# A change to a kernel

A Trainium2 kernel in Tile for eight cores. Each change is traced through the code before it is run; then its result is given, and at the end why.

## The inputs

From the reference program:

~~~python
D_MODEL = 1024
BATCH = 1
SEQ = 512
DEPTH = 2
MIX_WIDTH = D_MODEL
A_HEADS = 6
A_QK_DIM = 32
A_V_DIM = 2 * A_QK_DIM
A_WIDTH = A_HEADS * A_V_DIM
POOL_WINDOWS = (2, 4, 8, 16)
POOL_GROUP_DIM = 64
POOL_GROUPS = len(POOL_WINDOWS)
POOL_WIDTH = POOL_GROUPS * POOL_GROUP_DIM
C_HEADS = 6
C_KV_GROUPS = 2
C_HEADS_PER_GROUP = C_HEADS // C_KV_GROUPS
C_HEAD_DIM = 64
C_WIDTH = C_HEADS * C_HEAD_DIM
C_KV_WIDTH = C_KV_GROUPS * C_HEAD_DIM
CMP_BLOCK = 32
CMP_STRIDE = 16
SEL_BLOCK = 64
N_SEL = 16
WINDOW = 512
N_BRANCH = 3
FORCED_SCORE = 1.0e4
D_FF = 4 * D_MODEL
ROPE_THETA = 10000.0
LN_EPS = 1e-5
RMS_EPS = 1e-6
ALPHA = (2 * DEPTH) ** 0.25
BETA = (8 * DEPTH) ** -0.25
Q_BLOCK = 128
NSA_Q_BLOCK = 64
N_IN = sum(IN_SPLITS)
kernel_name = "hymba_diffattn_pool_nsa_deepnorm"
_drawn_inputs = setup_float32
def setup_float32(seed: int = 0) -> dict:
    key = jax.random.key(0)
    ks = jax.random.split(key, 22)
    def nrm(k, shape, s):
        return jax.random.normal(k, shape, jnp.float32) * s
    return {
        'x': nrm(ks[0], (BATCH, SEQ, D_MODEL), 1.0),
        'w_in': nrm(ks[1], (DEPTH, D_MODEL, N_IN), D_MODEL ** -0.5),
        'lam_q1': nrm(ks[2], (DEPTH, A_QK_DIM), 0.1),
        'lam_k1': nrm(ks[3], (DEPTH, A_QK_DIM), 0.1),
        'lam_q2': nrm(ks[4], (DEPTH, A_QK_DIM), 0.1),
        'lam_k2': nrm(ks[5], (DEPTH, A_QK_DIM), 0.1),
        'subln_g': 1.0 + nrm(ks[6], (DEPTH, A_V_DIM), 0.02),
        'w_pool': nrm(ks[7], (DEPTH, POOL_GROUPS, POOL_GROUP_DIM, POOL_GROUP_DIM), POOL_GROUP_DIM ** -0.5),
        'pool_scale': 1.0 + nrm(ks[8], (DEPTH, POOL_WIDTH), 0.1),
        'cmp_pe_k': nrm(ks[9], (DEPTH, CMP_BLOCK, C_HEAD_DIM), 0.1),
        'cmp_pe_v': nrm(ks[10], (DEPTH, CMP_BLOCK, C_HEAD_DIM), 0.1),
        'w_cmp_k': nrm(ks[11], (DEPTH, CMP_BLOCK, C_HEAD_DIM, C_HEAD_DIM), (CMP_BLOCK * C_HEAD_DIM) ** -0.5),
        'w_cmp_v': nrm(ks[12], (DEPTH, CMP_BLOCK, C_HEAD_DIM, C_HEAD_DIM), (CMP_BLOCK * C_HEAD_DIM) ** -0.5),
        'w_out': nrm(ks[13], (DEPTH, MIX_WIDTH, D_MODEL), BETA * MIX_WIDTH ** -0.5),
        'ln1_g': 1.0 + nrm(ks[14], (DEPTH, D_MODEL), 0.02),
        'ln1_b': nrm(ks[15], (DEPTH, D_MODEL), 0.02),
        'w_up': nrm(ks[16], (DEPTH, D_MODEL, D_FF), D_MODEL ** -0.5),
        'w_down': nrm(ks[17], (DEPTH, D_FF, D_MODEL), BETA * D_FF ** -0.5),
        'ln2_g': 1.0 + nrm(ks[18], (DEPTH, D_MODEL), 0.02),
        'ln2_b': nrm(ks[19], (DEPTH, D_MODEL), 0.02),
    }
def setup_float32(seed=0):
    import zlib
    import numpy as np
    out = dict(_drawn_inputs(seed))
    spreads = {}
    factors = {'lam_q1': 2.785,
     'lam_k1': 3.65,
     'lam_q2': 4.552,
     'subln_g': 8.0,
     'pool_scale': 2.735,
     'cmp_pe_k': 8.0,
     'cmp_pe_v': 3.469}
    for name, (base, spread) in spreads.items():
        noise = np.random.default_rng([zlib.crc32(name.encode()), seed]).standard_normal(out[name].shape)
        drawn = base * np.exp(spread * noise) if base else spread * noise
        out[name] = __import__('jax').numpy.asarray(drawn.astype(out[name].dtype))
    for name, factor in factors.items():
        out[name] = (out[name] * factor).astype(out[name].dtype)
    return out
def setup_inputs():
    return {k: jnp.asarray(v).astype(jnp.bfloat16) for k, v in setup_float32(0).items()}
~~~

## The kernel

This version passes the check below.

~~~python
import math
import ml_dtypes
import numpy as np
from concourse import mybir
import concourse.bass as bass
BF = mybir.dt.bfloat16
F32 = mybir.dt.float32
AF = mybir.ActivationFunctionType
OP = mybir.AluOpType
AX = mybir.AxisListType
T = 512
D = 1024
DEPTH = 2
ALPHA = (2 * DEPTH) ** 0.25
LN_EPS = 1e-5
RMS_EPS = 1e-6
NEG = -1e30
BIG = 3.0e38
GROUPS = [list(range(8))]
def input_shard_spec():
    eight = ("core_a", "core_b", "hbm")
    return {
        "w_up": (None, None, eight),
        "w_down": (None, eight, None),
    }
class InOrder:
    def __init__(self, tc, eng):
        self._tc, self._eng = tc, eng
    def __getattr__(self, name):
        fn = getattr(self._eng, name)
        def call(*a, **k):
            ins = fn(*a, **k)
            self._tc.keep_in_program_order(ins)
            return ins
        return call
class Packer:
    def __init__(self):
        self.parts, self.off, self.w = [], {}, 0
    def add(self, name, arr):
        arr = np.asarray(arr, np.float32)
        arr = arr.reshape(arr.shape[0], arr.shape[1], -1) if arr.ndim > 2 else arr
        self.off[name] = (self.w, arr.shape[-1])
        self.parts.append(arr)
        self.w += arr.shape[-1]
    def array(self):
        return np.concatenate(self.parts, axis=-1)
def per_core_tables():
    pk = Packer()
    c = np.arange(8)[:, None, None]
    i = (np.arange(128) % 64)[None, :, None]
    tq = 8 * i + c
    low = (np.arange(128) < 64)[None, :, None]
    def tab(dim):
        inv = 1.0 / (10000.0 ** (np.arange(0, dim, 2, dtype=np.float64) / dim))
        ang = tq * inv[None, None, :]
        return np.cos(ang), np.sin(ang)
    ca, sa = tab(32)
    cc, sc = tab(64)
    cos = np.where(low, np.concatenate([ca] * 4, -1), np.concatenate([cc] * 2, -1))
    sin = np.where(low, np.concatenate([-sa, sa, -sa, sa], -1), np.concatenate([-sc, sc], -1))
    qs = np.where(low, 32.0 ** -0.5, 64.0 ** -0.5)
    pk.add("cosk", cos)
    pk.add("sink", sin)
    pk.add("cosq", cos * qs)
    pk.add("sinq", sin * qs)
    r = np.arange(8)[:, None]
    def mask(tqq, n):
        tk = (8 * np.arange(n)[None, :] + r).reshape(1, 1, 8 * n)
        return np.where(tk <= tqq, 0.0, NEG)
    q32 = (np.arange(128) % 32)[None, :, None]
    pk.add("mLo", mask(8 * q32 + c, 32))
    pk.add("mHi", mask(8 * (q32 + 32) + c, 64))
    pk.add("mC", mask(tq, 64))
    n = np.arange(32)[None, None, :]
    okc = (16 * n + 31 <= tq) & (n < 31)
    pk.add("mCmp", np.where(okc, 0.0, NEG))
    pk.add("okr", (tq >= 31).astype(np.float32))
    p = np.arange(128)
    pr, pj = p // 16, p % 16
    M = np.zeros((8, 128, 4, 4, 64), np.float32)
    inv = np.zeros((8, 128, 2, 64), np.float32)
    q = np.arange(64)
    for cc_ in range(8):
        tqq = 8 * q + cc_
        for g, w in enumerate((2, 4, 8, 16)):
            cnt = np.minimum(tqq + 1, w)
            for kt in range(4):
                tkk = 8 * (16 * kt + pj) + pr
                inw = (tkk[:, None] <= tqq[None, :]) & (tkk[:, None] > tqq[None, :] - w)
                M[cc_, :, kt, g, :] = inw - cnt[None, :] * (tkk[:, None] == tqq[None, :])
            inv[cc_, (g % 2) * 64:(g % 2) * 64 + 64, g // 2, :] = 1.0 / cnt[None, :]
    pk.add("M", M.reshape(8, 128, -1))
    return pk.array().astype(ml_dtypes.bfloat16), pk.off, inv.reshape(8, 128, 128)
def const_tables():
    pk = Packer()
    p = np.arange(128)
    pk.add("ident", np.eye(128, dtype=np.float32))
    pk.add("mA", (p[:, None] // 32 == np.arange(4)[None, :]).astype(np.float32))
    hh, qq = p // 64, p % 32
    col = np.arange(64)
    pk.add("eyeA", ((hh[:, None] == col[None, :] // 32) & (qq[:, None] == col[None, :] % 32)).astype(np.float32))
    pk.add("bones", (p[:, None] // 64 == p[None, :] // 64).astype(np.float32) / 64.0)
    tt, aa = np.arange(64) // 16, np.arange(64) % 16
    sel = (p[:, None, None] % 16 == aa[None, None, :]) & (tt[None, None, :] == np.arange(4)[None, :, None])
    pk.add("sel", sel.astype(np.float32).reshape(128, 256))
    pair = (p[:, None] % 64 == p[None, :] % 64).astype(np.float32) / 1024.0
    return pk.array().astype(ml_dtypes.bfloat16), pk.off, pair
def kernel(tc, ins, outs):
    nc = tc.nc
    out = outs[0]
    V, A, G, PE, SP = (InOrder(tc, e) for e in (nc.vector, nc.scalar, nc.gpsimd, nc.tensor, nc.sync))
    pcb, pco, invt = per_core_tables()
    cb, co, pairt = const_tables()
    pc_d = nc.inline_tensor(pcb, name="pc_tab")
    inv_d = nc.inline_tensor(np.ascontiguousarray(invt, np.float32), name="inv_tab")
    cb_d = nc.inline_tensor(cb, name="const_tab")
    pair_d = nc.inline_tensor(np.ascontiguousarray(pairt, np.float32), name="pair_tab")
    nc.scalar.preload_act_table_set("natural_log_exp_and_others")
    pid = nc.sync.partition_id()
    with tc.sbuf_pool(name="sb", bufs=1) as sb, tc.sbuf_pool(name="wk", bufs=1) as wk, \
            tc.psum_pool(name="ps", bufs=1) as psp:
        cnt = [0]
        def S(shape, dt=BF, name=None):
            return sb.tile(shape, dt, name=name)
        BUFS = {"hr": 2, "xT": 2, "zb": 2, "Pt": 7, "PTC": 4, "PTA": 3, "Dg": 5, "rq": 4, "sm": 4, "rcp": 4}
        def W(shape, dt=BF, tag="w"):
            cnt[0] += 1
            return wk.tile(shape, dt, name=f"{tag}{cnt[0]}", tag=tag, bufs=BUFS.get(tag, 1))
        def P(nm, tag="S", dt=F32):
            cnt[0] += 1
            return psp.tile([128, 512 if dt == F32 else 1024], dt, name=f"P{nm}_{cnt[0]}", tag=f"b{tag}", bufs={"S": 3, "T": 3, "O": 2}[tag])
        xb = S([128, 512], name="xb")
        xv = ins["x"][0].rearrange("(i r) (n c) -> r n i c", r=8, n=2)
        for n in range(2):
            SP.dma_start(out=xb[64 * n:64 * n + 64, :], in_=xv[bass.ds(pid, 1), n].rearrange("o i c -> (o i) c"))
        ct = S([128, cb.shape[1]], name="ct")
        A.dma_start(out=ct[:], in_=cb_d[:, :])
        wT0 = S([128, 2, 8, 160], name="wT0")
        for h in range(2):
            v = ins["w_in"][0][:, 1280 * h:1280 * h + 1280].rearrange("(k p) (s c) -> s p k c", p=128, s=8)
            SP.dma_start(out=wT0[:, h], in_=v[bass.ds(pid, 1)].rearrange("o p k c -> (o p) k c"))
        wg = S([128, 2, 8, 18], name="wg")
        for l in range(DEPTH):
            A.dma_start(out=wg[:, l], in_=ins["w_in"][l].rearrange("(k p) c -> p k c", p=128)[:, :, 2560:2578])
        pct = S([128, pcb.shape[2]], name="pct")
        def C(name):
            o, w = co[name]
            return ct[:, o:o + w]
        def PC(name):
            o, w = pco[name]
            return pct[:, o:o + w]
        ident = C("ident")
        lamt = S([128, 4, 2, 32], name="lamt")
        prow = S([16, 64], name="prow")
        qrow = S([16, 128], name="qrow")
        wc = S([128, 2, 2, 4, 64], name="wc")
        invc = S([128, 2, 64], F32, name="invc")
        pairM = S([128, 128], F32, name="pairM")
        wpool = S([128, 2, 2, 64], name="wp")
        lamp = S([128, 2, 2, 32], F32, name="lamp")
        lamc = S([128, 2], F32, name="lamc")
        G.memset(qrow[:], 0.0)
        def small_loads():
            gated(pct[0:1, 0:1], pct[:], pc_d[bass.ds(pid, 1)].rearrange("o p f -> (o p) f"), xT[0:1, 0, 0:1])
            for kv, (pn, wn) in enumerate((("cmp_pe_k", "w_cmp_k"), ("cmp_pe_v", "w_cmp_v"))):
                wsrc = ins[wn][:, :, :, :].rearrange("l (a c) d e -> c d (l a) e", c=8)
                psrc = ins[pn][:, :, :].rearrange("l (a c) d -> c (l a) d", c=8)
                SP.dma_start(out=wc[0:64, kv].rearrange("p l a e -> p (l a) e"), in_=wsrc[bass.ds(pid, 1)].rearrange("o d a e -> (o d) a e"))
                SP.dma_start(out=prow[8 * kv:8 * kv + 8, :], in_=psrc[bass.ds(pid, 1)].rearrange("o a d -> (o a) d"))
            for kv in range(2):
                G.tensor_copy(wc[64:128, kv].rearrange("p l a e -> p (l a e)"), wc[0:64, kv].rearrange("p l a e -> p (l a e)"))
        def more_loads():
            SP.dma_start(out=qrow[0:2, 0:64], in_=ins["subln_g"][:, :])
            SP.dma_start(out=qrow[2:6, :], in_=ins["pool_scale"][:, :].rearrange("l (a p) -> (l a) p", p=128))
            for k, nm in enumerate(("lam_q1", "lam_k1", "lam_q2", "lam_k2")):
                SP.dma_start(out=lamt[:, k].rearrange("p a b -> p (a b)"), in_=ins[nm][:, :].flatten().partition_broadcast(128))
            for l in range(DEPTH):
                for gp in range(2):
                    SP.dma_start(out=wpool[64 * gp:64 * gp + 64, l], in_=ins["w_pool"][l].rearrange("(a g) c d -> g c a d", g=2)[gp])
            SP.dma_start(out=pairM[:], in_=pair_d[:, :])
            SP.dma_start(out=invc[:].rearrange("p a b -> p (a b)"), in_=inv_d[bass.ds(pid, 1)].rearrange("o p f -> (o p) f"))
        wout = [S([128, 8, 1024], name="wout")] * 2
        wup = [S([128, 8, 512], name="wup")] * 2
        wdn = [S([128, 4, 1024], name="wdn")] * 2
        lnp = S([128, 2, 4, 512], name="lnp")
        w1 = {nm: S([128, 2, 8, n], name=f"win{nm}") for nm, n in (("a", 512), ("b", 384), ("c", 384))}
        def gated(cell, o_ap, i_ap, gate):
            G.tensor_copy(cell, gate)
            SP.dma_start(out=o_ap, in_=i_ap)
        def load_wout(l, gate, part=None):
            w = ins["w_out"][l]
            for k0, k1 in (((0, 2),), ((2, 5),), ((0, 2), (2, 5)))[2 if part is None else part]:
                gated(wout[l][0:1, k0, 0:1], wout[l][:, k0:k1, :], w[128 * k0:128 * k1, :].rearrange("(k p) c -> p k c", p=128), gate)
            for g in range(0 if part == 0 else 2):
                r0 = 640 + 192 * g
                gated(wout[l][64 * g:64 * g + 1, 5, 0:1], wout[l][64 * g:64 * g + 64, 5:8, :], w[r0:r0 + 192, :].rearrange("(j e) c -> e j c", e=64), gate)
        def load_ffn(l, gate, which=("up", "down")):
            for kk in range(2 if "up" in which else 0):
                gated(wup[l][0:1, 4 * kk, 0:1], wup[l][:, 4 * kk:4 * kk + 4], ins["w_up"][l].rearrange("(k p) c -> p k c", p=128)[:, 4 * kk:4 * kk + 4], gate)
            for kk in range(2 if "down" in which else 0):
                gated(wdn[l][0:1, 2 * kk, 0:1], wdn[l][:, 2 * kk:2 * kk + 2], ins["w_down"][l].rearrange("(k p) c -> p k c", p=128)[:, 2 * kk:2 * kk + 2], gate)
        def load_ln(l):
            for k, nm in enumerate(("ln1_g", "ln1_b", "ln2_g", "ln2_b")):
                v = ins[nm][l].rearrange("(n c) -> n c", n=2)
                for n in range(2):
                    SP.dma_start(out=lnp[64 * n:64 * n + 64, l, k, :], in_=v[n].partition_broadcast(64))
        def load_win1(nm, gate, hs=(0, 1)):
            src = ins["w_in"][1].rearrange("(k p) c -> p k c", p=128)
            pieces = {"a": ((0, 0, 384, 896), (1, 0, 2048, 2560)), "b": ((0, 0, 0, 384), (1, 0, 1408, 1792)),
                      "c": ((0, 0, 896, 1280), (1, 0, 1280, 1408), (1, 128, 1792, 2048))}[nm]
            for h, o, a, b in pieces:
                if h not in hs:
                    continue
                gated(w1[nm][0:1, h, 0, o:o + 1], w1[nm][:, h, :, o:o + b - a], src[:, :, a:b], gate)
        VS = [S([128, 512], name=f"VS{l}") for l in range(DEPTH)]
        t1k = S([128, 384], name="t1k")
        t2k = S([128, 384], name="t2k")
        qC = S([128, 3, 2, 64], name="qC")
        kcp = S([128, 2, 32], F32, name="kcp")
        epsl = S([128, 2], F32, name="epsl")
        V.memset(epsl[:, 0:1], LN_EPS)
        V.memset(epsl[:, 1:2], RMS_EPS)
        G.memset(t1k[64:128, 256:384], 0.0)
        G.memset(t2k[64:128, 256:384], 0.0)
        G.memset(qC[:], 0.0)
        G.memset(kcp[:], 0.0)
        PJ = S([128, 8, 160], name="PJ")
        KT = S([128, 8, 5, 64], name="KT")
        VL = S([128, 4, 512], name="VL")
        VH = S([128, 4, 384], name="VH")
        KC = S([128, 8, 64], F32, name="KC")
        XA = S([128, 8, 8, 64], name="XA")
        RC = [S([128, 4, 512], name=f"RC{n}") for n in range(2)]
        FIN = XA[:].rearrange("p r k i -> p r (k i)")
        shared = [t[:] for t in (PJ, KT, VL, VH, KC, XA, *RC)]
        def transpose_x(zb, dst):
            pt = P("pt", "T", BF)
            for j in range(4):
                PE.transpose(pt[:, 128 * j:128 * j + 128], zb[:, 128 * j:128 * j + 128], ident)
            V.tensor_copy(dst[:].rearrange("p (n j) i -> p j n i", n=2), pt[:, 0:512].rearrange("p (j n i) -> p j n i", j=4, n=2))
        def keep_warm(n, src, tag="T"):
            wb = P("wb", tag)
            for _ in range(n):
                PE.matmul(wb[:], lhsT=src[:, 0:128], rhs=src, start=True, stop=True)
        def flat(t):
            return t[:].rearrange("p k i -> p (k i)")
        xres = xb
        xT = W([128, 8, 64], tag="xT")
        transpose_x(xb, xT)
        def rope_mul(src, lo, hd, cos, sin, t1, t2, e1, e2):
            b, n = src.shape[1], src.shape[2]
            h2 = hd // 2
            def v4(ap, h):
                return ap.rearrange("p b (h e) -> p b h e", e=h)
            e1.tensor_tensor(v4(t1, 64), v4(src, 64), cos[lo:lo + 64, 0:64].unsqueeze(1).unsqueeze(1).to_broadcast([64, b, n // 64, 64]), OP.mult)
            s5 = src.rearrange("p b (h t e) -> p b h t e", t=2, e=h2)
            d5 = t2.rearrange("p b (h t e) -> p b h t e", t=2, e=h2)
            for t in range(2):
                sb_ = sin[lo:lo + 64, t * h2:(t + 1) * h2].unsqueeze(1).unsqueeze(1).to_broadcast([64, b, n // hd, h2])
                e2.tensor_tensor(d5[:, :, :, t, :], s5[:, :, :, 1 - t, :], sb_, OP.mult)
        def layernorm(acc, res, l, which):
            g, b = lnp[:, l, 2 * which, :], lnp[:, l, 2 * which + 1, :]
            t = W([128, 512], F32, tag="lnt")
            st = W([128, 2, 2], F32, tag="lnst")
            jk = W([128, 512], BF, tag="lnjk")
            for h in range(2):
                c = slice(256 * h, 256 * h + 256)
                V.scalar_tensor_tensor(t[:, c], res[:, c], ALPHA, acc[:, c], OP.mult, OP.add, accum_out=st[:, h, 0:1])
                A.activation(jk[:, c], t[:, c], AF.Square, accum_out=st[:, h, 1:2])
            pm = P("pm", "T")
            for h in range(2):
                PE.matmul(pm[:, 0:2], lhsT=pairM[:], rhs=st[:, h, :], start=(h == 0), stop=(h == 1))
            keep_warm(5, jk[:])
            ms = W([128, 1], F32, tag="lnms")
            V.tensor_copy(ms[:], pm[:, 0:1])
            nv = W([128, 1], F32, tag="lnnv")
            V.scalar_tensor_tensor(nv[:], ms[:], ms[:], pm[:, 1:2], OP.mult, OP.subtract)
            rs = W([128, 1], F32, tag="lnrs")
            A.activation(rs[:], nv[:], AF.Ln, scale=-1.0, bias=epsl[:, 0:1])
            A.activation(rs[:], rs[:], AF.Exp, scale=-0.5)
            y = W([128, 512], BF, tag="lny")
            V.scalar_tensor_tensor(y[:], t[:], ms[:], g, OP.subtract, OP.mult)
            y2 = W([128, 512], BF, tag="lny2")
            zb = W([128, 512], BF, tag="zb")
            ca, cb_ = slice(0, 256), slice(256, 512)
            A.activation(y2[:, cb_], y[:, cb_], AF.Copy, scale=rs[:])
            V.scalar_tensor_tensor(zb[:, ca], y[:, ca], rs[:], b[:, ca], OP.mult, OP.add)
            V.tensor_tensor(zb[:, cb_], y2[:, cb_], b[:, cb_], OP.add)
            return zb
        with tc.collective(replica_groups=GROUPS, shared_outs=shared, sems=24) as cc:
            sem = iter(cc.sems)
            def send(*parts):
                s = next(sem)
                inc, dsts = 0, []
                for dst, src, pat in parts:
                    inc += cc.remote_dma_broadcast_einops(dst, src, remote_sem=s, **pat)
                    dsts.append(dst)
                cc.wait_inc(s, inc, acquire=dsts)
            def gather_x():
                for n in range(2):
                    send((XA[:, :, 4 * n:4 * n + 4, :], xT[:, 4 * n:4 * n + 4, :], dict(repeat="R p k i -> S p R k i")))
            gather_x()
            keep_warm(8, flat(xT))
            small_loads()
            load_wout(0, xT[0:1, 0, 0:1], 0)
            more_loads()
            def gate_matmul(l):
                pg = P("pg", "T")
                for k in range(8):
                    for g in range(2):
                        PE.matmul(pg[64 * g:64 * g + 64, 0:9], lhsT=xT[:, k, :], rhs=wg[:, l, k, 9 * g:9 * g + 9], start=(k == 0), stop=(k == 7))
                ge = W([128, 9], F32, tag="ge")
                V.tensor_scalar(ge[:], pg[:, 0:9], -1.0, 80.0, OP.mult, OP.min)
                A.activation(ge[:], ge[:], AF.Exp)
                V.tensor_scalar(ge[:], ge[:], 1.0, None, OP.add)
                gates = W([128, 3, 3], F32, tag="gates")
                V.reciprocal(gates[:].rearrange("p j r -> p (j r)"), ge[:])
                V.tensor_tensor(gates[:, :, 0], gates[:, :, 0], PC("okr").to_broadcast([128, 3]), OP.mult)
                return gates
            pjs = W([128, 8, 160], tag="pjs")
            pjb = [P("pj") for _ in range(3)]
            for n in range(2):
                for r in range(8):
                    b, o = r // 3, 160 * (r % 3)
                    for k in range(4 * n, 4 * n + 4):
                        for h in range(2):
                            PE.matmul(pjb[b][64 * h:64 * h + 64, o:o + 160], lhsT=XA[:, r, k, :], rhs=wT0[:, h, k, :],
                                      start=(r % 3 == 0 and k == 0), stop=(r in (2, 5, 7) and k == 7))
                    if n == 1 and r in (2, 5, 7):
                        dst = pjs[:, 3 * b:r + 1, :].rearrange("p r c -> p (r c)")
                        (A.copy if b != 1 else V.tensor_copy)(dst, pjb[b][:, 0:160 * (r % 3 + 1)])
            send((PJ[:], pjs[:], dict(rearrange="R p S f -> S p R f")))
            gates = gate_matmul(0)
            ptp = P("ptp", "T", BF)
            PE.transpose(ptp[0:64, 0:16], prow[:], ident[0:16, 0:16])
            prT = S([128, 16], name="prT")
            for h in range(2):
                V.tensor_copy(prT[64 * h:64 * h + 64, :], ptp[0:64, 0:16])
            pec = S([128, 4], F32, name="pec")
            pk0 = P("pk0", "T")
            for g in range(2):
                r = slice(64 * g, 64 * g + 64)
                for c4 in range(4):
                    kv, l = c4 // 2, c4 % 2
                    for a in range(4):
                        col = 8 * kv + 4 * l + a
                        PE.matmul(pk0[r, c4:c4 + 1], lhsT=wc[r, kv, l, a, :], rhs=prT[r, col:col + 1], start=(c4 == 0 and a == 0), stop=(c4 == 3 and a == 3))
            V.tensor_copy(pec[:], pk0[:, 0:4])
            gcol = S([128, 2], F32, name="gcol")
            pscol = S([128, 2, 2], F32, name="pscol")
            def lambdas():
                for k in range(2):
                    G.tensor_tensor(lamp[:, k], lamt[:, 2 * k], lamt[:, 2 * k + 1], OP.mult)
                lams = S([128, 2, 2], F32, name="lams")
                V.tensor_reduce(lams[:], lamp[:], AX.X, OP.add)
                lame = S([128, 2, 2], F32, name="lame")
                A.activation(lame[:].rearrange("p a b -> p (a b)"), lams[:].rearrange("p a b -> p (a b)"), AF.Exp)
                V.tensor_tensor(lamc[:], lame[:, 1, :], lame[:, 0, :], OP.subtract)
                for l in range(DEPTH):
                    li = 0.8 - 0.6 * math.exp(-0.3 * l)
                    V.tensor_scalar(lamc[:, l:l + 1], lamc[:, l:l + 1], -li, None, OP.add)
                V.memset(lamc[0:32, :], 1.0)
                V.memset(lamc[64:96, :], 1.0)
                ptq2 = P("ptq2", "T", BF)
                PE.transpose(ptq2[:, 0:16], qrow[:], ident[0:16, 0:16])
                V.tensor_copy(pscol[:].rearrange("p l a -> p (l a)"), ptq2[:, 2:6])
                for l in range(DEPTH):
                    li = 0.8 - 0.6 * math.exp(-0.3 * l)
                    for h in range(2):
                        V.tensor_scalar(gcol[64 * h:64 * h + 64, l:l + 1], ptq2[0:64, l:l + 1], 1.0 - li, None, OP.mult)
            for l in range(DEPTH):
                def keys(ka, ksw):
                    rope_mul(ka, 0, 32, PC("cosk"), PC("sink"), t1k[0:64, 0:384].unsqueeze(1), t2k[0:64, 0:384].unsqueeze(1), V, V)
                    rope_mul(ksw, 64, 64, PC("cosk"), PC("sink"), t1k[64:128, 0:256].rearrange("p (a e) -> p a e", a=2),
                             t2k[64:128, 0:256].rearrange("p (a e) -> p a e", a=2), V, V)
                def keys_t():
                    ptk = P("ptk", "T")
                    for t in range(3):
                        for i, tt in enumerate((t1k, t2k)):
                            PE.matmul(ptk[:, 128 * t:128 * t + 128], lhsT=tt[:, 128 * t:128 * t + 128], rhs=ident, start=(t == 0 and i == 0), stop=(t == 2 and i == 1))
                    KTs = W([128, 5, 64], tag="KTs")
                    V.tensor_copy(KTs[:].rearrange("p a b -> p (a b)"), ptk[:, 0:320])
                    send((KT[:], KTs[:], dict(repeat="R p a b -> S p R a b")))
                t1q = W([128, 384], tag="t1q")
                t2q = W([128, 384], tag="t2q")
                qcp = W([128, 384], tag="qcp")
                def queries(qa, qc):
                    rope_mul(qa, 0, 32, PC("cosq"), PC("sinq"), t1q[0:64, :].unsqueeze(1), t2q[0:64, :].unsqueeze(1), V, V)
                    rope_mul(qc.unsqueeze(1), 64, 64, PC("cosq"), PC("sinq"), t1q[64:128, :].unsqueeze(1), t2q[64:128, :].unsqueeze(1), G, V)
                qA = W([128, 3, 2, 4, 32], tag="qA")
                def queries_t():
                    ptq = P("ptq", "T")
                    for t in range(3):
                        for i, tt in enumerate((t1q, t2q)):
                            PE.matmul(ptq[:, 128 * t:128 * t + 128], lhsT=tt[:, 128 * t:128 * t + 128], rhs=ident, start=(t == 0 and i == 0), stop=(t == 2 and i == 1))
                    q4 = ptq[:, 0:384].rearrange("p (t s q) -> p t s q", t=3, s=2)
                    for t in range(3):
                        V.tensor_tensor(qA[:, t], q4[:, t, 0, :].rearrange("p (h q) -> p h q", h=2).unsqueeze(2).to_broadcast([128, 2, 4, 32]),
                                        C("mA").unsqueeze(1).unsqueeze(3).to_broadcast([128, 2, 4, 32]), OP.mult)
                    return q4
                def queries_c(q4):
                    for g in range(2):
                        r = slice(64 * g, 64 * g + 64)
                        A.copy(qC[r, :, g, :], q4[r, :, 1, :])
                def compressed(kcm, vcm):
                    c1 = W([128, 128], tag="c1")
                    c2 = W([128, 128], tag="c2")
                    rope_mul(kcm.unsqueeze(1), 64, 64, PC("cosk"), PC("sink"), c1[64:128, :].unsqueeze(1), c2[64:128, :].unsqueeze(1), G, V)
                    return c1, c2, vcm
                def compressed_t(c1, c2, vcm):
                    ptc = P("ptc", "T")
                    i64 = ident[64:128, 64:128]
                    PE.matmul(ptc[:, 64:128], lhsT=vcm, rhs=i64, start=True, stop=False)
                    PE.matmul(ptc[:, 0:64], lhsT=c1[64:128, :], rhs=i64, start=False, stop=False)
                    PE.matmul(ptc[:, 0:64], lhsT=c2[64:128, :], rhs=i64, start=False, stop=True)
                    kvT = W([128, 2, 64], tag="kvT")
                    A.copy(kvT[:].rearrange("p a b -> p (a b)"), ptc[:, 0:128])
                    return kvT
                def compressed_m(kvT):
                    pkc = P("pkc", "T")
                    for g in range(2):
                        lo = 64 * g
                        for kv in range(2):
                            kv2 = kvT[lo:lo + 64, kv, :].rearrange("p (n t) -> p t n", t=2)
                            for a in range(4):
                                PE.matmul(pkc[lo:lo + 64, 32 * kv:32 * kv + 31], lhsT=wc[lo:lo + 64, kv, l, a, :], rhs=kv2[:, a % 2, a // 2:a // 2 + 31],
                                          start=(kv == 0 and a == 0), stop=(kv == 1 and a == 3))
                    for kv in range(2):
                        V.tensor_scalar(kcp[:, kv, 0:31], pkc[:, 32 * kv:32 * kv + 31], pec[:, 2 * kv + l:2 * kv + l + 1], None, OP.add)
                    send((KC[:], kcp[:].rearrange("p a b -> p (a b)"), dict(repeat="R p f -> S p R f")))
                vpat = dict(repeat="R (k j) c -> S (R j) k c", sizes={"j": 16})
                VSl = VS[l]
                if l == 0:
                    PJf = PJ[:].rearrange("p r c -> p (r c)")
                    keys(PJf[0:64, 384:768].unsqueeze(1), PJf[64:128, 768:1280].rearrange("p (a w) -> p a w", a=2)[:, :, 0:128])
                    keys_t()
                    A.copy(qcp[64:128, :].rearrange("p (j g e) -> p g j e", g=2, j=3), PJf[64:128, 128:512].rearrange("p (g j e) -> p g j e", g=2, j=3))
                    queries(PJf[0:64, 0:384].unsqueeze(1), qcp[64:128, :])
                    A.copy(VSl[64:128, 0:256].rearrange("p (a w) -> p a w", a=2), PJf[64:128, 768:1280].rearrange("p (a w) -> p a w", a=2)[:, :, 128:256])
                    A.copy(VSl[64:128, 256:384], PJf[64:128, 0:128])
                    send((VL[:], PJf[0:64, 768:1280], vpat), (VH[:], VSl[64:128, 0:384], vpat))
                    cargs = compressed(PJf[64:128, 512:640], PJf[64:128, 640:768])
                    q4 = queries_t()
                    kvT = compressed_t(*cargs)
                    queries_c(q4)
                    lambdas()
                else:
                    def proj(nm, ks, ps):
                        n = w1[nm].shape[3]
                        for k in ks:
                            for h in range(2):
                                w = w1[nm][:, h, k, :]
                                if nm == "b" and h == 1:
                                    w = w.rearrange("p (g j e) -> p j g e", g=2, j=3)
                                PE.matmul(ps[64 * h:64 * h + 64, 0:n], lhsT=xT[:, k, :], rhs=w, start=(k == 0), stop=(k == 7))
                    pa, pb_, pc_ = P("pa"), P("pb"), P("pc")
                    proj("a", range(8), pa)
                    sa = W([128, 384], tag="sa")
                    A.copy(sa[:, 0:384], pa[:, 0:384])
                    A.copy(VSl[0:64, 0:128], pa[0:64, 384:512])
                    A.copy(VSl[64:128, 128:256], pa[64:128, 384:512])
                    keys(sa[0:64, :].unsqueeze(1), sa[64:128, :].rearrange("p (a w) -> p a w", a=3)[:, 0:3:2, :])
                    proj("b", range(6), pb_)
                    keys_t()
                    proj("b", range(6, 8), pb_)
                    sq_ = W([128, 384], tag="sqv")
                    A.copy(sq_[:], pb_[:, 0:384])
                    queries(sq_[0:64, :].unsqueeze(1), sq_[64:128, :])
                    proj("c", range(8), pc_)
                    gates = gate_matmul(1)
                    scv = W([128, 256], tag="scv")
                    A.copy(scv[64:128, :], pc_[64:128, 128:384])
                    A.copy(VSl[64:128, 256:384], pc_[64:128, 0:128])
                    A.copy(VSl[0:64, 128:512], pc_[0:64, 0:384])
                    q4 = queries_t()
                    cargs = compressed(scv[64:128, 0:128], scv[64:128, 128:256])
                    G.tensor_copy(VSl[64:128, 0:128], sa[64:128, 128:256])
                    send((VL[:], VSl[0:64, :], vpat), (VH[:], VSl[64:128, 0:384], vpat))
                    kvT = compressed_t(*cargs)
                    queries_c(q4)
                keep_warm(2, ct[:, 0:512], "O")
                compressed_m(kvT)
                if l == 1:
                    load_wout(1, kcp[0:1, 0, 0:1], 1)
                    load_ln(1)
                if l == 0:
                    load_wout(0, kcp[0:1, 0, 0:1], 1)
                    load_ln(0)
                    load_ffn(0, kcp[0:1, 0, 0:1], ("up",))
                    load_win1("a", kcp[0:1, 0, 0:1])
                    load_win1("b", kcp[0:1, 0, 0:1], (0,))
                eyeL = W([128, 64], tag="eyeL")
                oA, oC = P("oA", "O"), P("oC", "O")
                tiles = [("A", t, h) for t in range(3) for h in range(2)] + [("C", br, j) for br in range(2) for j in range(3)]
                st = {}
                PTA = {t: W([128, 4, 2, 64], tag="PTA") for t in range(3)}
                OFF = (0, 128, 224, 288)
                def scale_masks():
                    G.tensor_scalar(eyeL[:], C("eyeA"), lamc[:, l:l + 1], 1.0, OP.mult, OP.mult)
                def stage_s(i):
                    kind, x, y = tiles[i]
                    ps = P("s")
                    if kind == "A":
                        nk, lt, kt_i, mask = (32, 64)[y], qA[:, x, y].rearrange("p u q -> p (u q)"), 2 * x, PC(("mLo", "mHi")[y])
                    else:
                        nk, lt, kt_i, mask = 64, qC[:, y].rearrange("p g q -> p (g q)"), 1 + 2 * x, PC("mC")
                    sv = ps[:, 0:8 * nk]
                    PE.matmul(sv, lhsT=lt, rhs=KT[:, :, kt_i, 0:nk], start=True, stop=True)
                    st[i] = (sv, nk, mask)
                def stage_e(i):
                    sv, nk, mask = st[i]
                    nm = W([128, 1], F32, tag="rq")
                    V.tensor_tensor_reduce(out=sv, in0=sv, in1=mask, scale=-1.0, scalar=BIG, op0=OP.add, op1=OP.min, accum_out=nm[:])
                    Pt = W([128, 4, 8, 16], tag="Pt")
                    sm = W([128, 1], F32, tag="sm")
                    A.activation(Pt[:, 0:nk // 16].rearrange("p k r a -> p r k a"), sv.rearrange("p (r k a) -> p r k a", r=8, a=16), AF.Exp, scale=-1.0, bias=nm[:], accum_out=sm[:])
                    st[i] = (Pt, sm)
                def stage_d(i):
                    kind, x, y = tiles[i]
                    Pt, sm = st[i]
                    rg = W([128, 1], F32, tag="rcp")
                    V.reciprocal(rg[:], sm[:])
                    Dg = W([128, 128], tag="Dg")
                    if kind == "A":
                        G.tensor_scalar(Dg[:, 0:64], eyeL[:], rg[:], 1.0, OP.mult, OP.mult)
                    else:
                        (V if i >= 10 else G).tensor_scalar(Dg[:], ident, rg[:], gates[:, y, 1 + x:2 + x], OP.mult, OP.mult)
                    st[i] = (Pt, Dg)
                def stage_t(i):
                    kind, x, y = tiles[i]
                    Pt, Dg = st[i]
                    pt = P("t", "T")
                    if kind == "A":
                        nkt = 2 + 2 * y
                        for kt in range(nkt):
                            PE.matmul(pt[:, 64 * kt:64 * kt + 64], lhsT=Pt[:, kt].rearrange("p r a -> p (r a)"), rhs=Dg[:, 0:64], start=(kt == 0), stop=(kt == nkt - 1))
                        (V.tensor_copy if y == 0 else A.copy)(PTA[x][:, 0:nkt, :, 32 * y:32 * y + 32], pt[:, 0:64 * nkt].rearrange("p (k h q) -> p k h q", h=2, q=32))
                    else:
                        d3 = Dg[:].rearrange("p (g q) -> p g q", g=2)
                        for kt in range(4):
                            n = 64 - 16 * kt
                            PE.matmul(pt[:, OFF[kt]:OFF[kt] + 2 * n].rearrange("p (g q) -> p g q", g=2), lhsT=Pt[:, kt].rearrange("p r a -> p (r a)"),
                                      rhs=d3[:, :, 16 * kt:64], start=(kt == 0), stop=(kt == 3))
                        PTC = W([128, 320], tag="PTC")
                        (V.tensor_copy if i in (7, 9, 11) else A.copy)(PTC[:], pt[:, 0:320])
                        st[i] = PTC
                def stage_pv(i):
                    kind, x, y = tiles[i]
                    if kind == "A":
                        if y == 0:
                            return
                        for h in range(2):
                            for kt in range(4):
                                lo = 16 * kt
                                PE.matmul(oA[64 * h:64 * h + 64, 64 * x + lo:64 * x + 64], lhsT=VL[:, kt, 64 * (2 * x + h):64 * (2 * x + h) + 64],
                                          rhs=PTA[x][:, kt, h, lo:64], start=(x == 0 and kt == 0), stop=(x == 2 and kt == 3))
                    else:
                        PTC = st[i]
                        for g in range(2):
                            for kt in range(4):
                                n = 64 - 16 * kt
                                PE.matmul(oC[64 * g:64 * g + 64, 64 * y + 16 * kt:64 * y + 64], lhsT=VH[:, kt, 128 * x + 64 * g:128 * x + 64 * g + 64],
                                          rhs=PTC[:, OFF[kt] + g * n:OFF[kt] + g * n + n], start=(i == 6 and kt == 0), stop=(i == 11 and kt == 3))
                mixT = W([128, 8, 64], tag="mixT")
                sq = W([128, 192], tag="sq")
                rst = W([128, 192], F32, tag="rst")
                kcs = W([128, 64], tag="kcs")
                sx = W([128, 3, 32], F32, tag="sx")
                vcT = W([32, 128], tag="vcT")
                ncm = W([128, 3], F32, tag="ncm")
                pce = W([128, 3, 32], tag="pce")
                cs = W([128, 3], F32, tag="cs")
                pcw = W([128, 3, 32], tag="pcw")
                pwT = W([32, 3, 2, 64], tag="pwT")
                yT = W([128, 2, 64], tag="yT")
                bk = {}
                def rms_1():
                    A.activation(sq[:], oA[:, 0:192], AF.Square)
                def rms_2():
                    bk["ms"] = P("pms", "T")
                    PE.matmul(bk["ms"][:, 0:192], lhsT=C("bones"), rhs=sq[:], start=True, stop=True)
                def rms_2b():
                    A.activation(rst[:], bk["ms"][:, 0:192], AF.Ln, bias=epsl[:, 1:2])
                    A.activation(rst[:], rst[:], AF.Exp, scale=-0.5)
                def rms_3():
                    V.scalar_tensor_tensor(mixT[:, 0:3, :].rearrange("p a q -> p (a q)"), oA[:, 0:192], gcol[:, l:l + 1], rst[:], OP.mult, OP.mult)
                k1 = W([128, 4, 64], F32, tag="k1")
                k2 = W([128, 2, 64], F32, tag="k2")
                def cmp_0a():
                    G.tensor_tensor(k1[:], KC[:, 0:4], KC[:, 4:8], OP.add)
                def cmp_0b():
                    G.tensor_tensor(k2[:], k1[:, 0:2], k1[:, 2:4], OP.add)
                    G.tensor_tensor(kcs[:], k2[:, 0], k2[:, 1], OP.add)
                def cmp_1():
                    bk["sc"], bk["vc"] = P("psc", "T"), P("pvc", "T")
                    for j in range(3):
                        PE.matmul(bk["sc"][:, 32 * j:32 * j + 32], lhsT=qC[:, j].rearrange("p g q -> p (g q)"), rhs=kcs[:, 0:32], start=(j == 0), stop=(j == 2))
                    PE.matmul(bk["vc"][0:32, 0:128], lhsT=kcs[:, 32:64], rhs=ident, start=True, stop=True)
                def cmp_2():
                    V.tensor_tensor(sx[:], bk["sc"][:, 0:96].rearrange("p (j n) -> p j n", j=3), PC("mCmp").unsqueeze(1).to_broadcast([128, 3, 32]), OP.add)
                    V.tensor_reduce(ncm[:], sx[:], AX.X, OP.max, negate=True)
                    A.copy(vcT[:], bk["vc"][0:32, 0:128])
                def cmp_3():
                    G.tensor_tensor(sx[:], sx[:], ncm[:].unsqueeze(2).to_broadcast([128, 3, 32]), OP.add)
                def cmp_4():
                    A.activation(pce[:].rearrange("p j n -> p (j n)"), sx[:].rearrange("p j n -> p (j n)"), AF.Exp)
                def cmp_5():
                    V.tensor_reduce(cs[:], pce[:], AX.X, OP.add)
                    V.reciprocal(cs[:], cs[:])
                    G.tensor_tensor(cs[:], cs[:], gates[:, :, 0], OP.mult)
                    G.tensor_tensor(pcw[:], pce[:], cs[:].unsqueeze(2).to_broadcast([128, 3, 32]), OP.mult)
                def cmp_6():
                    bk["tw"] = P("ptw", "T")
                    for j in range(3):
                        PE.matmul(bk["tw"][0:32, 128 * j:128 * j + 128], lhsT=pcw[:, j, :], rhs=ident, start=(j == 0), stop=(j == 2))
                def cmp_7():
                    V.tensor_copy(pwT[:].rearrange("p j g q -> p (j g q)"), bk["tw"][0:32, 0:384])
                def cmp_8():
                    for g in range(2):
                        PE.matmul(oC[64 * g:64 * g + 64, 0:192], lhsT=vcT[:, 64 * g:64 * g + 64], rhs=pwT[:, :, g, :], start=False, stop=False)
                def pool_1():
                    bk["py"] = py = P("py", "T")
                    for gp in range(2):
                        for pr, (Vx, off) in enumerate(((VL, 384), (VH, 256))):
                            g = 2 * pr + gp
                            for kt in range(4):
                                PE.matmul(py[64 * gp:64 * gp + 64, 64 * pr:64 * pr + 64], lhsT=Vx[:, kt, off + 64 * gp:off + 64 * gp + 64],
                                          rhs=PC("M").rearrange("p (k g q) -> p k g q", k=4, g=4)[:, kt, g, :], start=(pr == 0 and kt == 0), stop=(pr == 1 and kt == 3))
                def pool_2():
                    V.tensor_tensor(yT[:], bk["py"][:, 0:128].rearrange("p (a q) -> p a q", a=2), invc[:], OP.mult)
                def pool_3():
                    bk["pb"] = pb = P("pb", "T")
                    for gp in range(2):
                        for pr in range(2):
                            r = slice(64 * gp, 64 * gp + 64)
                            PE.matmul(pb[r, 64 * pr:64 * pr + 64], lhsT=wpool[r, l, pr, :], rhs=yT[r, pr, :], start=(pr == 0), stop=(pr == 1))
                def pool_4():
                    for pr in range(2):
                        A.activation(mixT[:, 3 + pr, :], bk["pb"][:, 64 * pr:64 * pr + 64], AF.Copy, scale=pscol[:, l, pr:pr + 1])
                def out_proj(ks):
                    for k in ks:
                        for n in range(2):
                            PE.matmul(po[64 * n:64 * n + 64, :], lhsT=mixT[:, k, :], rhs=wout[l][:, k, 512 * n:512 * n + 512], start=(k == 3), stop=(k == 7))
                qf = qA[:].rearrange("p t h u q -> p (t h u q)")
                extra = {0: (scale_masks,), 3: (cmp_0a,), 4: (cmp_0b,), 5: (pool_1,), 6: (pool_2, cmp_1), 7: (cmp_2, cmp_3), 8: (cmp_4, pool_3),
                         9: (pool_4, cmp_5), 10: (cmp_6,)}
                stage_s(0)
                for i in range(12):
                    if i + 1 < 12:
                        stage_s(i + 1)
                    stage_e(i)
                    if i >= 2:
                        stage_d(i - 2)
                    if i >= 4:
                        stage_t(i - 4)
                    if i >= 6:
                        stage_pv(i - 6)
                    if i < 4:
                        keep_warm(2 if i % 2 else 1, ct[:, 0:512])
                    if i in (7, 8, 9):
                        PE.matmul(oA[:, 192:448], lhsT=qf[:, 0:128], rhs=qf[:, 0:256], start=False, stop=False)
                    for fn in extra.get(i, ()):
                        fn()
                rms_1()
                stage_d(10)
                stage_t(8)
                stage_pv(6)
                stage_d(11)
                rms_2()
                stage_t(9)
                stage_pv(7)
                stage_t(10)
                cmp_7()
                stage_pv(8)
                stage_t(11)
                rms_2b()
                cmp_8()
                stage_pv(9)
                po = P("po", "S")
                out_proj((3, 4))
                stage_pv(10)
                stage_pv(11)
                rms_3()
                out_proj((0, 1, 2))
                A.copy(mixT[:, 5:8, :].rearrange("p a q -> p (a q)"), oC[:, 0:192])
                out_proj(range(5, 8))
                keep_warm(3, flat(mixT))
                zb = layernorm(po[:], xres, l, 0)
                xres = zb
                xT = W([128, 8, 64], tag="xT")
                transpose_x(zb, xT)
                gather_x()
                keep_warm(6, flat(xT))
                if l == 0:
                    load_ffn(0, xT[0:1, 0, 0:1], ("down",))
                    load_win1("b", xT[0:1, 0, 0:1], (1,))
                    load_win1("c", xT[0:1, 0, 0:1])
                    load_wout(1, xT[0:1, 0, 0:1], 0)
                hid = W([128, 4, 512], tag="hid")
                def r3(ap):
                    return ap.rearrange("p (r t a) -> p r t a", t=4, r=8)
                ub = [P("up", "S"), P("up", "S"), P("up", "S"), P("up", "T")]
                for f in range(4):
                    for k in range(4):
                        PE.matmul(ub[f][:], lhsT=wup[l][:, k, 128 * f:128 * f + 128], rhs=XA[:, :, k, :], start=(k == 0), stop=False)
                for f in range(4):
                    for k in range(4, 8):
                        PE.matmul(ub[f][:], lhsT=wup[l][:, k, 128 * f:128 * f + 128], rhs=XA[:, :, k, :], start=False, stop=(k == 7))
                    hr = W([128, 512], F32, tag="hr")
                    A.activation(hr[:], ub[f][:], AF.Relu)
                    V.tensor_tensor(hid[:, f, :].rearrange("p (t r a) -> p r t a", t=4, r=8), r3(hr[:]), r3(ub[f][:]), OP.mult)
                parts = [W([128, 4, 512], tag=f"part{n}") for n in range(2)]
                d0 = [P("d0", "T"), P("d0", "T"), P("d0", "O"), P("d0", "O")]
                for f in range(4):
                    for t in range(4):
                        PE.matmul(d0[t][:], lhsT=hid[:, f, 128 * t:128 * t + 128], rhs=wdn[l][:, f, 0:512], start=(f == 0), stop=(f == 3))
                for t in range(4):
                    (V.tensor_copy if t % 2 == 0 else A.copy)(parts[0][:, t, :], d0[t][:])
                rpat = dict(rearrange="R (S a) t c -> S (R a) t c")
                send((RC[0][:], parts[0][:], rpat))
                for t in range(4):
                    ps = P("d1")
                    for f in range(4):
                        PE.matmul(ps[:], lhsT=hid[:, f, 128 * t:128 * t + 128], rhs=wdn[l][:, f, 512:1024], start=(f == 0), stop=(f == 3))
                    (V.tensor_copy if t % 2 == 0 else A.copy)(parts[1][:, t, :], ps[:])
                    if t % 2 == 1:
                        send((RC[1][:, t - 1:t + 1], parts[1][:, t - 1:t + 1], rpat))
                if l == 0:
                    load_ffn(1, parts[1][0:1, 3, 0:1])
                pr_ = P("pr", "O")
                sel = C("sel").rearrange("p (t i) -> p t i", t=4)
                for n in range(2):
                    for t in range(4):
                        PE.matmul(pr_[64 * n:64 * n + 64, :], lhsT=sel[:, t, :], rhs=RC[n][:, t, :], start=(t == 0), stop=(t == 3))
                keep_warm(3, RC[1][:, 3, :])
                zb = layernorm(pr_[:], xres, l, 1)
                if l + 1 < DEPTH:
                    xres = zb
                    xT = W([128, 8, 64], tag="xT")
                    transpose_x(zb, xT)
                else:
                    for h in range(2):
                        send((FIN[:, :, 256 * h:256 * h + 256], zb[:, 256 * h:256 * h + 256], dict(repeat="R p f -> S p R f")))
        ov = out[0].rearrange("(i r) (n c) -> n i r c", r=8, n=2)
        for h in range(2):
            c = slice(256 * h, 256 * h + 256)
            SP.dma_start(out=ov[0][:, :, c], in_=FIN[0:64, :, c])
            nc.scalar.dma_start(out=ov[1][:, :, c], in_=FIN[64:128, :, c])
~~~

## The check

Each version is built for the chip and then run in the instruction-level simulator with its race detector on. The run must end, and the outputs must be finite and agree with the reference within bounds. A version can fail by a data race, a semaphore race, a deadlock, NaN or inf, wrong values, a read of memory that it has not written, or a refusal by the build. The simulator fills memory that was never written with NaN and refuses most reads of bytes that still belong to an earlier tile. Tile gives a tile its slot at its first write; tiles of one tag take their slots in the order in which the code first writes them, while other ready work may be reordered; a deadlock over slots is found when the kernel is built.

## Change 1, to the kernel above

~~~diff
--- before.py
+++ after.py
@@ -644,6 +644,9 @@
                 qf = qA[:].rearrange("p t h u q -> p (t h u q)")
                 extra = {0: (scale_masks,), 3: (cmp_0a,), 4: (cmp_0b,), 5: (pool_1,), 6: (pool_2, cmp_1), 7: (cmp_2, cmp_3), 8: (cmp_4, pool_3),
                          9: (pool_4, cmp_5), 10: (cmp_6,)}
+                def spare(bank, n):
+                    for _ in range(n):
+                        PE.matmul(bank[:, 192:448], lhsT=qf[:, 0:128], rhs=qf[:, 0:256], start=False, stop=False)
                 stage_s(0)
                 for i in range(12):
                     if i + 1 < 12:
@@ -658,7 +661,9 @@
                     if i < 4:
                         keep_warm(2 if i % 2 else 1, ct[:, 0:512])
                     if i in (7, 8, 9):
-                        PE.matmul(oA[:, 192:448], lhsT=qf[:, 0:128], rhs=qf[:, 0:256], start=False, stop=False)
+                        spare(oA, 1)
+                    if i in (10, 11):
+                        spare(oC, 2)
                     for fn in extra.get(i, ()):
                         fn()
                 rms_1()
@@ -666,12 +671,15 @@
                 stage_t(8)
                 stage_pv(6)
                 stage_d(11)
+                spare(oC, 2)
                 rms_2()
                 stage_t(9)
                 stage_pv(7)
+                spare(oC, 2)
                 stage_t(10)
                 cmp_7()
                 stage_pv(8)
+                spare(oC, 2)
                 stage_t(11)
                 rms_2b()
                 cmp_8()
~~~

### Trace

1. The hunks.
 - Hunk 1 adds `spare(bank, n)`: n matmuls into `bank[:, 192:448]`, 128 partitions by 256 fp32 columns, `start=False, stop=False`, operands from `qf` (the tile `qA`).
 - Hunk 2 replaces the direct `oA` matmul at i = 7, 8, 9 by `spare(oA, 1)`, and adds `spare(oC, 2)` at i = 10 and 11. It touches the two banks of PSUM tag `bO`.
 - Hunk 3 adds `spare(oC, 2)` after `stage_d(11)`, after `stage_pv(7)` and after `stage_pv(8)`.
 - No semaphore, pool tag or buffer count changes.

2. Operands. `qf` flattens `qA` [128, 3, 2, 4, 32] to 768 columns, so `qf[:, 0:128]` and `qf[:, 0:256]` are in range. `queries_t` writes all three t before any stage. Columns 192:448 lie within the 512 fp32 of one bank. Both operands are bf16 in SBUF and the output is PSUM: legal.

3. `spare(oA, 1)` emits the same instruction as the removed line. When was `oA` opened? At i = 6, `stage_pv(0)` returns on `y == 0`. At i = 7, `stage_pv(1)` has x = 0, y = 1 and issues `start=(x == 0 and kt == 0)` for h = 0 and h = 1. Those two matmuls clear the bits of the whole bank on partitions 0-63 and 64-127. The spare at i = 7 stands after `stage_pv(1)`, so it finds clear bits in 192:448 and overwrites; i = 8 and 9 add onto its own values. Closed by the position of `stage_pv(i - 6)` above the `if`.

4. When is `oC` opened? Its only start is `start=(i == 6 and kt == 0)` in `stage_pv(6)`. Inside the loop the largest argument is 11 - 6 = 5, an A tile. `stage_pv(6)` therefore comes after the loop, following `stage_d(10)` and `stage_t(8)`. The spares at i = 10 and i = 11, four matmuls, precede it in program order on TensorE, and the Trainium skill's PSUM page says matmul writes land in issue order. These are now the first writes of `oC`, and none carries a start.

5. Does moving the first write of `oC` from after the loop to i = 10 cause a slot deadlock? Tag `bO` has two buffers. The order of first writes stays `wb` of `keep_warm(2, ct[:, 0:512], "O")`, then `oA` at i = 7, then `oC`. No other `bO` tile is first written before both are read; `d0` comes much later. The slot is free by i = 10, so there is no deadlock.

6. What do the first spares on `oC` meet in columns 192:448? The Trainium skill's PSUM page says a matmul without the first flag adds where the written bit is set and overwrites where it is clear, and that bits stay with the physical bank. In layer 1 the earlier users of the two `bO` banks are layer 0's `d0[2]` and `d0[3]`, each written on [128, 512] with `start=(f == 0)`, then `pr_` and `wb`, also full width. Every one leaves bits set on all 512 columns and all quadrants. Whichever slot `oC` takes, nothing clears those bits before i = 10. The spare thus adds onto bytes last written by another tile, which is a read of them.

7. Layer 0 at i = 10: the only earlier `bO` tiles are `wb` and `oA`. If `oC` takes the bank of `wb`, its 512 columns carry set bits and the same stale read occurs already here. If it takes the other bank, that bank was never written by this kernel, and the result depends on the initial bits, which the printed lines do not fix. Layer 1 meets the fault in either case.

8. Would the values be harmed? `stage_pv(6)` with kt = 0 clears both partition halves of the bank, so columns 0:192 are then overwritten and accumulated as before. Columns 192:448 are never read: the copy into `mixT` takes `oC[:, 0:192]`. Numerically the output would be unchanged, so wrong values are not the first failure; the stale accumulation itself is.

9. The later spares. The one after `stage_d(11)` follows `stage_pv(6)`, so the bits are clear in 192:448 and it overwrites. Those after `stage_pv(7)` and `stage_pv(8)` add to its values. They do not touch bits in 0:192, since bits are per column. `rms_1` reads `oA`, another bank. The ScalarE read of `oC` comes after all of them, and Tile orders that dependency.

10. Weighing. Deadlock, operand legality and arithmetic in the used columns close. The fault is `spare(oC, 2)` at i = 10: accumulation into a bank no start has opened for this tile, certain to meet another tile's set bits by layer 1. The simulator follows written bits and refuses reads of an earlier tile's bytes, so the forecast is a refusal of that read. The residual doubt is whether an accumulate onto never-used columns is treated as such a read.

Verdict before the run: it reads memory that it has not written, or goes out of bounds (chance of passing: 17 in 100).

### Result

The version read memory that it had not written, or went out of bounds.

~~~text
concourse.bass_interp.WorkerFailure: Worker process crashed during simulation: 1 (exit code 1), 2 (exit code 1), 4 (exit code 1), 5 (exit code 1), 6 (exit code 1), 7 (exit code 1), 8 (exit code 1)
Worker 1 raised RuntimeError: Attempt to read data for psum tensor PoC_29_528 (id: 16) accessed memory that's potentially conflicting with
- Pwb_25_478 (line 131, id: 13)
(The other workers' errors are in this exception's `raised`, and on stderr.)
~~~

## Trying a fix

Steps 7 and 10 found it. Worker 1's PoC_29_528 (id 16) is `oC`, and Pwb_25_478 (line 131, id 13) is the `keep_warm` tile whose set bits `spare(oC, 2)` meets at i = 10. Both loop pairs need a bank already opened; `oA` is open from i = 7.

~~~diff
--- before.py
+++ after.py
@@ -657,4 +657,6 @@
                     if i >= 4:
                         stage_t(i - 4)
+                    if i in (10, 11):
+                        spare(oA, 2)
                     if i >= 6:
                         stage_pv(i - 6)
@@ -663,6 +665,4 @@
                     if i in (7, 8, 9):
                         spare(oA, 1)
-                    if i in (10, 11):
-                        spare(oC, 2)
                     for fn in extra.get(i, ()):
                         fn()
~~~

All four loop spares now add onto columns 192:448 that the i = 7 spare wrote in `oA`, before `stage_pv(5)` and its stop. The first write of `oC` is again `stage_pv(6)`, whose two starts clear all four quadrants before the three remaining `oC` pairs. Only `oA[:, 0:192]` is read, and no tile or buffer is added. The small doubt is a fault that the first one hid among the later `oC` spares. Chance of passing: 93 in 100.

The patched version passed the check.

The pass confirms that the read is gone and that no second fault stood behind it; the patched version was not run on a chip. The patch cures the fault: the spares at i = 10 and 11 now add onto columns their own tile wrote. It gives up the two `oC` pairs in the loop, and `rms_1` now waits for four more matmuls into `oA`.

## Why change 1 failed

The deciding rule is on the Trainium skill's PSUM page: a matmul without the first flag adds where the written bit is set and overwrites where it is clear. Before the change, `stage_pv(6)`, which carries the start, was the first write of `oC`, so its bank's bits were cleared first.

A chip would not be harmed by the early spares: columns 192:448 are never read, and `stage_pv(6)` clears the bits on both partition halves before the used columns are accumulated. The refusal is the simulator's.

The trace in hindsight. Steps 4, 6 and 7 decided it and hold. Step 7 left open which bank `oC` takes in layer 0; the message settles it as the bank of `wb`, so the failure comes a layer before the one that step 7 called certain. The doubt in step 10 is settled too: an add onto columns that no later line reads was refused all the same. Step 9's account of the later `oC` spares agrees with the run, since the patched version keeps all three pairs and passes.

To carry over. When filler matmuls with `start=False` are added to a PSUM accumulator, check that in the columns they name the written bits are clear or the tile itself has already written, even if those columns are never read. The tile's own start matmul in the same bank and quadrants, earlier in issue order, gives this.
